# A change to a kernel

A Trainium2 kernel in Tile. Each change is traced through the code before it is run; then its result is given, and at the end why.

## The inputs

From the reference program:

~~~python
D_MODEL = 2048
BATCH = 1
SEQ = 128
DEPTH = 1
DEC_BATCH = 1
DEC_SEQ = 512
PAST_LEN = 128
GRID_W = 64
MLA_HEADS = 8
QK_NOPE = 128
QK_ROPE = 64
V_HEAD = 128
Q_LORA = 512
KV_LORA = 256
MLA_WIDTH = MLA_HEADS * V_HEAD
ROPE_AXIS_FREQS = QK_ROPE // 4
ROPE_THETA = 10000.0
Q_BLOCK = 128
RWKV_HEADS = 16
RWKV_HEAD = 64
RWKV_WIDTH = RWKV_HEADS * RWKV_HEAD
DECAY_LORA = 64
ICLR_LORA = 64
GATE_LORA = 128
MIX_WIDTH = MLA_WIDTH + RWKV_WIDTH
OFF_KV = Q_LORA
OFF_KR = OFF_KV + KV_LORA
OFF_RW = OFF_KR + QK_ROPE
RW_COLS = 3 * RWKV_WIDTH + DECAY_LORA + ICLR_LORA + GATE_LORA
IN_COLS = OFF_RW + RW_COLS
D_FF = ((8 * D_MODEL + 3 * 256 - 1) // (3 * 256)) * 256
LN_EPS = 1e-5
RMS_EPS = 1e-6
GN_EPS = 64e-5
ALPHA = (2.0 * DEPTH) ** 0.25
BETA = (8.0 * DEPTH) ** -0.25
kernel_name = "hymba_mla_rwkv7_flow_step"
F32 = jnp.float32
~~~

The reference program's inputs, by name, type and shape:

~~~text
x_prompt: float32 [1, 128, 2048]
x_sample: float32 [1, 512, 2048]
cache_ckv: float32 [1, 1, 128, 256]
cache_krope: float32 [1, 1, 128, 64]
state_wkv_fwd: float32 [1, 1, 16, 64, 64]
state_wkv_bwd: float32 [1, 1, 16, 64, 64]
c: float32 [1, 2048]
c_ctx: float32 [2048]
w_mod: float32 [1, 2048, 12288]
b_mod: float32 [1, 12288]
w_in: float32 [1, 2048, 4160]
q_norm_g: float32 [1, 512]
kv_norm_g: float32 [1, 256]
w_uq: float32 [1, 512, 1536]
w_uk: float32 [1, 256, 1024]
w_uv: float32 [1, 256, 1024]
tok_shift_mu: float32 [1, 3328]
w0_fwd: float32 [1, 1024]
w_up_fwd: float32 [1, 64, 1024]
a0_fwd: float32 [1, 1024]
a_up_fwd: float32 [1, 64, 1024]
w0_bwd: float32 [1, 1024]
w_up_bwd: float32 [1, 64, 1024]
a0_bwd: float32 [1, 1024]
a_up_bwd: float32 [1, 64, 1024]
g_up: float32 [1, 128, 1024]
k_k: float32 [1, 1024]
k_a: float32 [1, 1024]
r_k: float32 [1, 1024]
gn_g: float32 [1, 1024]
gn_b: float32 [1, 1024]
w_out: float32 [1, 2048, 2048]
ln1_g: float32 [1, 2048]
ln1_b: float32 [1, 2048]
w_ffn_gate: float32 [1, 2048, 5632]
w_ffn_up: float32 [1, 2048, 5632]
w_ffn_down: float32 [1, 5632, 2048]
ln2_g: float32 [1, 2048]
ln2_b: float32 [1, 2048]
~~~

## The kernel

This version passes the check below. Parts that the changes do not touch are left out, as marked.

~~~python
import math
from contextlib import ExitStack
import concourse.bass as bass
import concourse.tile as tile
from concourse import mybir
from concourse._compat import with_exitstack
F32 = mybir.dt.float32
F32R = mybir.dt.float32r
AF = mybir.ActivationFunctionType
ALU = mybir.AluOpType
AX = mybir.AxisListType
PSUM = bass.MemoryType.PSUM
P = 128
NS = 512
NP = 128
NT = NS + NP
HN = NT // 2
NK = NT + NP
HK = NK // 2
D = 2048
KT = D // P
# ... lines 22 to 39 left out
CST = {}
_off = 0
for _n, _w in (("ident", 128), ("gmask", 128), ("lmask", 32), ("par", 2), ("blk", 128), ("cen", 128), ("blk2", 2), ("sel", 2),
               ("ones", 1), ("rst", 384), ("rot", 128)):
    CST[_n] = (_off, _w)
# ... lines 45 to 48 left out
N_W = 6
N_RAW = 3
# ... lines 51 to 57 left out
RANK_S = 1
# ... lines 59 to 62 left out
HOPS = ({"load": 3.73, "pow": 3.84, "kk": 1.18, "dec": 1.25, "prep": 1.68, "vr": 2.17, "tv": 0.36, "bk": 0.36, "gram": 1.35,
         "inv": 12.0, "d32": 1.2, "d32b": 1.92, "d64": 1.44, "d64b": 1.44, "x": 0.48, "s": 0.85, "p": 0.72,
         "bon0": 0.92, "bon": 0.36, "cen0": 0.0, "cen": 0.36, "ysq": 0.28, "pow2": 3.84, "gup0": 0.0, "gup": 0.36,
         "wm": 5.98, "ev": 1.0, "sq": 3.77},
        {"load": 3.69, "pow": 2.76, "kk": 0.42, "dec": 1.0, "prep": 3.6, "vr": 1.2, "tv": 0.85, "bk": 0.54, "gram": 1.35,
         "inv": 14.0, "d32": 1.51, "d32b": 1.96, "d64": 1.3, "d64b": 1.44, "x": 0.61, "s": 0.85, "p": 0.72,
         "bon0": 0.94, "bon": 0.36, "cen0": 0.0, "cen": 0.51, "ysq": 0.71, "pow2": 3.84, "gup0": 0.0, "gup": 0.36,
         "rms": 2.33, "krs": 7.15, "rope": 0.6, "sc": 0.0, "turn": 0.0, "val": 0.0})
N_WS = 2
ATT_POS = 23
N_A = 18
N_K = 12
N_F = 63
N_Q = 4
N_R = 10
NORM0 = "V"
NORM1 = "V"
N_PRE = 6
DONE0 = 0
E_OFF = 1
SP_END = 12
DONE1 = 0
LAST = 6
N_BOTH = 3
NORM3 = "V"
class Tensor:
    def __init__(self, eng):
        self.eng, self.now = eng, 0.0
    def matmul(self, out, lhsT, rhs, start, stop, share=1.0):
        n = 1
        for s in rhs.shape[1:]:
            n *= s
        k, m = lhsT.shape[0], lhsT.shape[-1]
        if rhs.dtype == F32R and n >= 256:
            t = n
        else:
            t = 4 * max(n, 16) * (0.25 if m <= 32 and n > 64 else 0.7 if m <= 32 else 0.8 if m <= 64 else 1.0)
        self.now += share * t / 2400.0
        self.eng.matmul(out, lhsT, rhs, start=start, stop=stop)
    def transpose(self, out, x, ident):
        self.now += 0.11
        self.eng.transpose(out, x, ident)
# ... lines 105 to 107 left out
class Jobs:
    def __init__(self, pe):
        self.pe, self.live = pe, []
    def spawn(self, gen, rank):
        job = Job(gen, rank)
        job.ready = self.pe.now
        self.live.append(job)
# ... lines 115 to 133 left out
def step_kernel(ctx: ExitStack, tc: tile.TileContext, a: dict, o: dict, upto: int = 99, npairs: int = NPAIR, dbg=None):
    nc = tc.nc
    HOP = dict(HOPS[0])
    V, A, G, DMA = nc.vector, nc.scalar, nc.gpsimd, nc.sync
    T = Tensor(nc.tensor)
    cp = ctx.enter_context(tc.tile_pool(name="cp", bufs=1))
    sctx = ExitStack()
    sp = sctx.enter_context(tc.tile_pool(name="sp", bufs=1))
    acc_ps = sctx.enter_context(tc.tile_pool(name="accps", bufs=2, space=PSUM))
    m_ps = sctx.enter_context(tc.tile_pool(name="mps", bufs=3, space=PSUM))
    dram = ctx.enter_context(tc.tile_pool(name="dram", bufs=1, space=bass.MemoryType.DRAM))
    uid = [0]
    def nm(s):
        uid[0] += 1
        return f"{s}_{uid[0]}"
    def tile_(name, n, tag, bufs, dtype=F32):
        return sp.tile([P, n], dtype, tag=tag, name=nm(name), bufs=bufs)
    rctx = ExitStack()
    rp = rctx.enter_context(tc.tile_pool(name="rp", bufs=1))
    def rtile(name, n, tag, bufs, dtype=F32):
        return rp.tile([P, n], dtype, tag=tag, name=nm(name), bufs=bufs)
    def slot(name, dtype=F32):
# ... lines 156 to 166 left out
    def xps():
        return m_ps.tile([P, 512], F32, tag="x", name=nm("x"), bufs=1)
    vec = cp.tile([P, NV], F32, name="vec")
    DMA.dma_start(out=vec, in_=a["vecs"])
    cst = sp.tile([P, CST["rot"][0]], F32, name="cst")
    DMA.dma_start(out=cst, in_=a["consts"][:, :CST["rot"][0]])
    def vcol(name, i=0, n=1):
        return vec[:, VEC[name][0] + i: VEC[name][0] + i + n]
    def con(name):
        return cst[:, CST[name][0]: CST[name][0] + CST[name][1]]
    ident = con("ident")
    mhalf = cp.tile([P, 16], F32, name="mhalf")
    G.memset(mhalf, -0.5)
    def tt(eng, out, x, y, op):
        eng.tensor_tensor(out=out, in0=x, in1=y, op=op)
# ... lines 182 to 187 left out
        V.scalar_tensor_tensor(out=out, in0=x, scalar=s, in1=y, op0=op0, op1=op1)
    def act(out, x, f, bias=0.0, scale=1.0):
        A.activation(out, x, f, bias=bias, scale=scale)
# ... lines 191 to 200 left out
    def load_raw(src):
        raw = tile_("raw", 512, "raw", N_RAW)[:, :src.shape[-1]]
        DMA.dma_start(out=raw, in_=src)
        return raw
    def split_w(r):
# ... lines 206 to 209 left out
        tt(V, lo, r, hi.bitcast(F32), ALU.subtract)
        return hi, lo
    def split_x(x, mk, n=NT):
        hi, lo = mk("xh", F32R), mk("xl", F32R)
        A.copy(hi[:, :n], x)
        tt(V, lo[:, :n], x, hi[:, :n].bitcast(F32), ALU.subtract)
        return hi, lo
    def mm3(ps, w, cols, x, first, last):
        (wh, wl), (xh, xl) = w, x
        for i, (ww, xx) in enumerate(((wh, xh), (wh, xl), (wl, xh))):
# ... lines 220 to 227 left out
    class Weights:
        def __init__(self, srcs):
            self.srcs = iter(srcs)
            self.raw, self.ahead = None, None
            self.get()
            self.get()
        def get(self):
            w, self.ahead = self.ahead, None if self.raw is None else split_w(self.raw)
            src = next(self.srcs, None)
            self.raw = None if src is None else load_raw(src)
            return w
    def big(ps, ws, xs):
        for g in range(len(xs) // 4):
            yield from granule(ps, ws.get(), g, xs)
    def tiles(srcs, n, g0=0):
        return (src[g0 + g] for src in srcs for g in range(n))
    def run(gen):
        for _ in gen:
# ... lines 246 to 252 left out
    def wmod_first(n, c0, w):
        m = 1024 // w
        held = []
        for k in range(0, KT, m):
            raw = rtile("wm", 2 * NT, "w", N_W)[:, :1024].rearrange("p (k c) -> p k c", k=m)
            DMA.dma_start(out=raw, in_=a["w_mod"][n, k: k + m, :, c0: c0 + w].rearrange("k p c -> p k c"))
            held += [raw[:, j] for j in range(m)]
# ... lines 260 to 263 left out
    def wmod_ahead(n):
        for k in range(0, KT, 4):
            raw = hp.tile([P, 2048], F32, tag="wm4", name=nm("wm4"), bufs=1).rearrange("p (k c) -> p k c", k=4)
            DMA.dma_start(out=raw, in_=a["w_mod"][n, k: k + 4].rearrange("k p c -> p k c"))
            yield HOP["wm"]
            for j in range(4):
                yield raw[:, j]
    def wmod_chunk(n, raws, c0=0, w=512):
        ps = xps()
        kt = 0
        for raw in raws:
            if isinstance(raw, float):
                yield raw
                continue
            g = kt % 4
            T.matmul(ps[32 * g: 32 * g + 32, :w], cs[:, 2 * kt: 2 * kt + 32], raw, start=kt < 4, stop=kt >= 12)
            kt += 1
        ev = edge("ev")
        V.tensor_copy(ev[:, :w], ps[:, :w])
        yield HOP["ev"]
        p2 = xps()
        nb = w // P
        for b in range(nb):
            T.matmul(p2[:, 2 * b: 2 * b + 2], ev[:, b * P: b * P + P], con("sel"), start=True, stop=True)
# ... lines 288 to 304 left out
    hp = hctx.enter_context(tc.tile_pool(name="hp", bufs=1))
    ct = hp.tile([P, KT, 2], F32, name="ct")
    DMA.dma_start(out=ct, in_=a["cT"])
    cs = hp.tile([P, 2 * KT + 30], F32, name="cs")
    G.memset(cs, 0.0)
    ctt = hp.tile([P, KT, 2], F32, name="ctt")
    act(ctt, ct, AF.Tanh, scale=0.5)
    ts(V, ctt, ctt, 0.5, 0.5)
    tt(V, cs[:, :2 * KT], ctt.rearrange("p k c -> p (k c)"), ct.rearrange("p k c -> p (k c)"), ALU.mult)
    def hslot(name, dtype=F32):
        return hp.tile([P, NT], dtype, tag="hs", name=nm(name), bufs=32)
    rkv_d = [[dram.tile([P, NT], F32, name=f"rkv{i}{j}") for j in range(3)] for i in range(npairs)]
    att_d = [dram.tile([P, NT], F32, name=f"att{j}") for j in range(7)]
    mix_d = [dram.tile([P, NT], F32, name=f"mix{j}") for j in range(16)]
    def long(name):
        return rtile(name, 2 * NT, "w", N_W)
    def token_shift(p0, p1, mi, mk=edge):
        u, t, s = mk("u"), mk("t"), mk("us")
        G.memset(u[:, 0:1], 0.0)
        G.memset(u[:, 513:514], 0.0)
        G.memset(u[:, 642:643], 0.0)
# ... lines 326 to 328 left out
        tt(G, t[:, :641], u[:, 0:641], u[:, 2:643], ALU.add)
# ... lines 330 to 337 left out
    part = [slot("part") for _ in range(N_PART)]
    jobs = Jobs(T)
    order = ExitStack()
    order.enter_context(tc.manual_schedule(engines={mybir.EngineType.PE}))
    def first_mods():
        for k0, nk in GROUPS:
# ... lines 344 to 346 left out
            for kt in range(k0, k0 + nk):
                x, h = slot("x"), edge("h")
                DMA.dma_start(out=x, in_=a["xT"][kt])
                h1.append(modulate(x, h, hslot, 0, 1, kt))
# ... lines 351 to 357 left out
    def low_rank():
        for cols, t in token_shift(ps0[:, 0, :HN], ps0[:, 1, :HN], 0):
# ... lines 360 to 367 left out
            tt(V, xl[0:64, cols], t[0:64], xw[0:64, cols].bitcast(F32), ALU.subtract)
            tt(V, xl[64:128, cols], t[64:128], xa[64:128, cols].bitcast(F32), ALU.subtract)
# ... lines 370 to 374 left out
    def first_tiles():
        fs = (0, *range(2, 2 + N_PART), 1)
        ws = Weights(a["w_in"][f, k0 // 4][:, k0 % 4 * P: (k0 % 4 + nk) * P] for k0, nk in GROUPS for f in fs)
        for k0, nk in GROUPS:
            last = k0 + nk == KT
# ... lines 380 to 382 left out
            for f in fs:
                w = ws.get()
                if f < 2:
                    for k in range(nk):
                        kt = k0 + k
                        yield from mm3((ps0, ps1)[f], w, k * P, h1[kt], kt == 0, kt == KT - 1)
# ... lines 389 to 408 left out
        fs = list(range(2 + N_PART, ATT_POS)) + list(range(26, 30)) + list(range(ATT_POS, 26)) + list(range(30, 33))
# ... lines 410 to 511 left out
        ps = mps()
# ... lines 513 to 531 left out
        ps = bank()
# ... lines 533 to 560 left out
    def rwkv_load(i):
        sh = {"carry": rtile("cy", 2 * C, "cy", 1)}
        raw = load_raw(a["lora"][i])
        lw = sh["lw"] = rtile("lw", 512, "lw", 1, F32R)
        A.copy(lw, raw)
        for r_, c_ in ((slice(64, 128), slice(0, 256)), (slice(0, 64), slice(256, 512))):
# ... lines 567 to 577 left out
        for (c0, w), ps in zip(SPL, spread(rn, 2)):
# ... lines 579 to 582 left out
    def rwkv_decays(i, j, sh):
        k, kk, lw, ks = (sh[n] for n in ("k", "kk", "lw", "ks"))
        ld, ta = slot("ld"), slot("ta")
        for g, sg_ in enumerate(SEG):
# ... lines 587 to 608 left out
        for g, sg_ in enumerate(SEG):
            stt(nb[:, sg_], ta[:, sg_], 1.0, turn(kk[:, sg_], g, j), ALU.add, ALU.mult)
        ts(V, ta, ta, ka_h[:, i: i + 1], ka_c[:, i: i + 1])
        for g, sg_ in enumerate(SEG):
            tt(V, ta[:, sg_], ta[:, sg_], turn(k[:, sg_], g, j), ALU.mult)
        for g, sg_ in enumerate(SEG):
            n_ = ks[:, sg_]
            src = turn(ta[:, sg_], g, j)
            if j == 0:
                A.copy(n_, src)
            else:
                tt(G, n_, n_, src, ALU.add)
        return dict(ld=ld, ta=ta, dd=dd, nb=nb, dc=dc)
    def rwkv_prep(i, j, sh, u):
# ... lines 623 to 625 left out
        pr = u["pr"] = [wide("pr") for _ in range(2)]
        dd5 = ch(dd)
        for h in range(2):
# ... lines 629 to 631 left out
            for g, es in enumerate(CHS):
# ... lines 633 to 637 left out
                tt(G, pr[h][rh, es, 1, :], rv_, dd5[rh, es, :], ALU.mult)
# ... lines 639 to 641 left out
    def rwkv_turned(i, j, sh, u):
        nk, cy = u["nk"], sh["carry"]
        sv_, bk = u["sv"], u["bk"]
        for h in range(2):
            if j == 0:
                for d, q in ((0, 0), (1, 6)):
                    DMA.dma_start(out=sv_[rows(h), q, h, :], in_=a["states"][d, i, rows(h)])
                G.memset(sv_[rows(h), 4, h, :], 0.0)
            else:
                G.tensor_copy(sv_[rows(h), 2:7:4, h, :], cy[rows(h)].rearrange("p (d v) -> p d v", v=C))
                G.memset(sv_[rows(h), 0, h, :], 0.0)
        yield 0.4
        for e0, n in EG:
            ps = mps()
            for e in range(n):
                T.transpose(ps[:, e * P: e * P + P], nk[:, e0 + e].rearrange("p b t -> p (b t)"), ident)
            A.copy(bk[:, e0: e0 + n].rearrange("p c b t -> p (c b t)"), ps[:, :n * P])
            yield HOP["bk"]
    def rwkv_grams(i, j, sh, u):
        nk, pr, v = u["nk"], u["pr"], sh["v"]
        sv_, zv, u["bk"] = u["sv"], u["zv"], _ = wide("sv"), wide("zv"), wide("bk")
        mab, mrb = u["mab"], u["mrb"] = ch(slot("mab")), ch(slot("mrb"))
        def values(g):
# ... lines 665 to 667 left out
            for c in range(w_ // C):
                for h in range(2):
                    T.matmul(ps[hrow(h), cc(c)], src[rows(h), cc(c)], ident[rows(h), rows(h)], start=True, stop=True)
# ... lines 671 to 673 left out
        for n_, (e0, n) in enumerate(EG):
# ... lines 675 to 688 left out
            if n_:
                values(n_ - 1)
            yield 2 * HOP["gram"]
    EG = ((0, 4), (4, 4), (8, 2))
    def rwkv_chain(i, j, sh, u):
# ... lines 694 to 697 left out
            sh["fs"] = rtile("fs", 2 * C, "fs", 2)
            sh["y"] = slot("y")
        y, fs = sh["y"], sh["fs"]
# ... lines 701 to 712 left out
        def outputs(e):
# ... lines 714 to 716 left out
            for l, q in enumerate(qs_):
# ... lines 718 to 720 left out
            for l, q in enumerate(qs_):
# ... lines 722 to 724 left out
            for l, q in enumerate(qs_):
# ... lines 726 to 731 left out
        for e in range(4):
            qs_ = lanes(e)
            px = mps()
            for l, q in enumerate(qs_):
# ... lines 736 to 741 left out
            for h in range(2):
                rh = rows(h)
                if 0 in ls:
                    tt(G, lane2(sd, h), both(sv_, h, e), dc[rh, first[0] + e: first[1] + e + 1: gap].unsqueeze(2).broadcast_to([C, 2, C]),
                       ALU.mult)
                if 2 in ls:
                    ts(G, sd[rh, cc(2)], sv_[rh, qs_[2], h, :], dc[rh, qs_[2]: qs_[2] + 1])
# ... lines 749 to 753 left out
            for l, q in enumerate(qs_):
# ... lines 755 to 790 left out
    def rwkv_post(i, sh):
        ks, y = sh["ks"], sh["y"]
        gw = rtile("gw", P, "gw", 1)
        DMA.dma_start(out=gw, in_=a["g_up"][i])
        ysq, sg = slot("ysq"), slot("sg")
        DMA.dma_start(out=sg, in_=sg_d)
# ... lines 797 to 807 left out
        for (c0, w), ps in zip(SPL, spread(rn, 2)):
            tt(V, y[:, c0: c0 + w], y[:, c0: c0 + w], ps[:, :w], ALU.mult)
        act(y, y, AF.Identity, bias=vcol("gnb", i), scale=vcol("gng", i))
        tt(G, y, y, ks, ALU.add)
# ... lines 812 to 817 left out
        for out, src in ((slice(0, 256), slice(0, 256)), (slice(256, NS), slice(384, NT)), (slice(NS, NT), slice(256, 384))):
            DMA.dma_start(out=mix_d[8 + i][:, out], in_=y[:, src])
    def rwkv():
# ... lines 821 to 836 left out
        for i in range(npairs):
            for j in range(2):
# ... lines 839 to 841 left out
                side = jobs.spawn(beside_second(i, sh) if j else beside_first(i, sh, last), RANK_S)
# ... lines 843 to 846 left out
                yield side
                if side.result:
                    sh, u = side.result
# ... lines 850 to 865 left out
    if upto < 3:
        jobs.run()
        order.close()
        if dbg and "rw" in dbg:
            t = edge("dbg")
            DMA.dma_start(out=t[:, :NT], in_=mix_d[8])
            DMA.dma_start(out=dbg["rw"], in_=t[:, :NT])
        rctx.close()
        return
    HOP.update(HOPS[1])
    SCALE = 1.0 / math.sqrt(192.0)
    actx = ExitStack()
    ap_ = actx.enter_context(tc.tile_pool(name="ap", bufs=1, reuse_waits="tile"))
    def aslot(name, dtype=F32):
        return ap_.tile([P, NT], dtype, tag="as", name=nm(name), bufs=N_A)
    def kslot(name, dtype=F32):
        return ap_.tile([P, NK], dtype, tag="ak", name=nm(name), bufs=N_K)
    def rms(j0, n, gname, mk):
        raw = []
        for j in range(n):
            t = mk("araw")
            DMA.dma_start(out=t[:, :NT], in_=att_d[j0 + j])
            raw.append(t)
        yield HOP["rms"]
        pss = spread(rms_s[:, 0:5] if j0 == 0 else rms_s[:, 5:10], 1, acc())
        for j in range(n):
            for (c0, w), ps in zip(SPL, pss):
                stt(raw[j][:, c0: c0 + w], raw[j][:, c0: c0 + w], vcol(gname, j), ps[:, :w], ALU.mult, ALU.mult)
        return raw
    def attention():
        qn = [split_x(t, aslot) for t in (yield from rms(0, 4, "qg", aslot))]
        ckv = yield from rms(4, 2, "kvg", kslot)
        cks = []
        for j in range(2):
            c = ckv[j]
            A.copy(c[:, NT:NK], c[:, NS:NT])
            DMA.dma_start(out=o["ckv"][j], in_=c[:, NT:NK])
            DMA.dma_start(out=c[:, NS:NT], in_=a["ckv_c"][:, j, :])
            hi, lo = kslot("ch", F32R), kslot("cl", F32R)
            A.copy(hi, c)
            tt(V, lo, c, hi.bitcast(F32), ALU.subtract)
            cks.append((hi, lo))
        del ckv, c
        cosn, sinn = edge("cos"), edge("sin")
        DMA.dma_start(out=cosn[:, :NS], in_=a["rope"][0])
        DMA.dma_start(out=sinn[:, :NS], in_=a["rope"][1])
        rot = ap_.tile([P, P], F32, name="rot")
        DMA.dma_start(out=rot, in_=a["consts"][:, CST["rot"][0]:])
        def rope(x):
            ps = mps()
            T.matmul(ps, rot, x[:, :NS], start=True, stop=True)
            t = aslot("rp")
            tt(V, t[:, :NS], ps, sinn[:, :NS], ALU.mult)
            tt(G, x[:, :NS], x[:, :NS], cosn[:, :NS], ALU.mult)
            tt(V, x[:, :NS], x[:, :NS], t[:, :NS], ALU.add)
        krs = kslot("krs")
        DMA.dma_start(out=krs[:, :NS], in_=att_d[6][:, :NS])
        DMA.dma_start(out=krs[:, NS:NT], in_=a["kr_c"])
        DMA.dma_start(out=krs[:, NT:NK], in_=att_d[6][:, NS:NT])
        DMA.dma_start(out=o["krope"], in_=krs[0:64, NT:NK])
# ... lines 926 to 928 left out
        krl = [kslot("krl", F32R) for _ in range(2)]
        A.copy(krh, krs)
        for h in range(2):
            G.memset(krl[h][rows(1 - h)].bitcast(F32), 0.0)
            tt(V, krl[h][rows(h)], krs[rows(h)], krh[rows(h)].bitcast(F32), ALU.subtract)
# ... lines 934 to 937 left out
        def uq():
            ps = acc()
            w = aw.get()
# ... lines 941 to 943 left out
        def rope_part():
            ps = yield from uq()
            q = aslot("qr")
# ... lines 947 to 949 left out
            t = aslot("qt")
            for h in range(2):
                DMA.dma_start(out=t[rows(1 - h)], in_=q[rows(h)])
            hi = aslot("qi", F32R)
            A.copy(hi, t)
            out = [aslot("qx", F32R) for _ in range(2)]
            for h in range(2):
                A.copy(out[h][rows(h)], q[rows(h)])
                ro = rows(1 - h)
                tt(V, out[h][ro], t[ro], hi[ro].bitcast(F32), ALU.subtract)
            return out
        def nope_part():
            ps = yield from uq()
            hi, lo = aslot("qh", F32R), aslot("ql", F32R)
            act(sv(hi), pv(ps), AF.Copy, scale=SCALE)
            stt(sv(lo), pv(ps), SCALE, sv(hi).bitcast(F32), ALU.mult, ALU.subtract)
            return hi, lo
        def keys():
            wh, wl = aw.get()
            ps = acc()
            for k in range(2):
                xh, xl_ = cks[k]
                for i, (w, x) in enumerate(((wh, xh), (wh, xl_), (wl, xh))):
# ... lines 973 to 978 left out
            tt(V, kv(lo), ps[:, :, :HK], kv(hi).bitcast(F32), ALU.subtract)
            return hi, lo
        def values_of_pair():
            wh, wl = aw.get()
            vs = [kslot("vS"), kslot("vS")]
            for c0, n in ((0, 4), (4, 2)):
                ps = acc()
                for c in range(n):
                    i = 0
                    for k in range(2):
                        ws_ = slice(256 * k, 256 * k + 256)
                        ks_ = slice((c0 + c) * P, (c0 + c) * P + P)
                        for x, w in ((cks[k][0], wh), (cks[k][1], wh), (cks[k][0], wl)):
# ... lines 992 to 1006 left out
        def prepare(hd):
            if hd % 2 == 0:
                qx = yield from rope_part()
                vs = yield from values_of_pair()
            else:
                qx, vs = (heads[hd - 1][n] for n in ("qx", "vs"))
# ... lines 1013 to 1015 left out
            heads[hd] = dict(q=q, qx=qx, k=k, vs=vs, vS=vs[hd % 2], out=aslot("att"))
        def product(ps, hd, qs, ks):
            hh = heads[hd]
            (qh, ql), (kh, kl), qx = hh["q"], hh["k"], hh["qx"][hd % 2]
            for l, r, n in ((qh[:, qs], kh[:, ks], 0), (qh[:, qs], kl[:, ks], 1), (ql[:, qs], kh[:, ks], 2),
                            (qx[:, qs], krh[:, ks], 3), (qx[:, qs], krl[hd % 2][:, ks], 4)):
                T.matmul(ps, l, r, start=n == 0, stop=n == 4)
        def scores(hd, qb):
            ps = acc()
            for hf in range(2):
                product(ps[:, hf, :HN], hd, slice(qb * P, qb * P + P), slice(hf * HN, hf * HN + HN))
                yield 0.0
            p = aslot("P")
            rc = softmax(pv(ps), sv(p))
            ts(G, p, p, rc, 0.0)
            return p
        def prompt_scores(hd):
            hh = heads[hd]
            ps = mps()
            product(ps[:, :2 * P], hd, slice(NS, NT), slice(NS, NK))
            ps = ps[:, P:]
            p = hh["pp"] = ap_.tile([P, 2 * P], F32, tag="pp", name=nm("pp"), bufs=1)
            rc = softmax(ps[:, :P].unsqueeze(1), p[:, :P].unsqueeze(1))
            ts(G, p[:, :P], p[:, :P], rc, 0.0)
        def prompt_turn(hd):
            p = heads[hd]["pp"]
            ps = mps()
            T.transpose(ps[:, :P], p[:, :P], ident)
            A.copy(p[:, P:2 * P], ps[:, :P])
        def prompt_values(hd):
            hh = heads[hd]
            ps = mps()
            T.matmul(ps[:, :P], hh["vS"][:, NT:NK], hh["pp"][:, P:2 * P], start=True, stop=True)
            A.copy(hh["out"][:, NS:NT], ps[:, :P])
        def turned(p):
            pt = aslot("PT")
            pp = acc()
            for h_, (c0, w) in enumerate(SPL):
                for c in range(w // P):
                    T.transpose(pp[:, h_, c * P: c * P + P], p[:, c0 + c * P: c0 + c * P + P], ident)
            for h_, (c0, w) in enumerate(SPL):
                (V.tensor_copy if h_ else A.copy)(pt[:, c0: c0 + w], pp[:, h_, :w])
            return pt
        def values(hd, qb, pt):
            hh = heads[hd]
            qs = slice(qb * P, qb * P + P)
            if qb == 0:
                hh["po"] = xps()
            for c in range(5):
                T.matmul(hh["po"][:, qs], hh["vS"][:, c * P: c * P + P], pt[:, c * P: c * P + P], start=c == 0, stop=c == 4)
            if qb == 3:
                A.copy(hh["out"][:, :NS], hh["po"])
                DMA.dma_start(out=mix_d[hd], in_=hh["out"])
        yield from prepare(0)
        ps_ = [(yield from scores(0, 0)), (yield from scores(0, 1))]
        for n in range(32):
            hd, qb = divmod(n, 4)
            yield 3.0 if n + 2 >= 32 else HOP["turn"]
            pt = turned(ps_.pop(0))
            yield 0.0
            if qb == 1 and hd < 7:
                yield from prepare(hd + 1)
            if n + 2 < 32:
                ps_.append((yield from scores(*divmod(n + 2, 4))))
            if qb < 3:
                (prompt_scores, prompt_turn, prompt_values)[qb](hd)
            yield 1.5 if n + 2 >= 32 else HOP["val"]
            values(hd, qb, pt)
            yield 0.0
    jobs.spawn(attention(), RANK_A)
    jobs.run()
    order.close()
    actx.close()
    rctx.close()
    if dbg and "mix" in dbg:
        for j in range(16):
            t = edge("dbg")
            DMA.dma_start(out=t[:, :NT], in_=mix_d[j])
            DMA.dma_start(out=dbg["mix"][j], in_=t[:, :NT])
    sctx.close()
    if upto < 4:
        return
    fp = ctx.enter_context(tc.tile_pool(name="fp", bufs=1, reuse_waits="tile"))
    b_ps = ctx.enter_context(tc.tile_pool(name="bps", bufs=8, space=PSUM, reuse_waits="tile"))
    def ftile(name, n, tag, bufs, dtype=F32):
        return fp.tile([P, n], dtype, tag=tag, name=nm(name), bufs=bufs)
    def fslot(name, dtype=F32):
        return ftile(name, NT, "fs", N_F, dtype)
    def tmp(name, dtype=F32):
        return ftile(name, HN, "ev", 8, dtype)
    def bank():
        return b_ps.tile([P, 512], F32, tag="b", name=nm("b"))
    idn = fp.tile([P, P], F32, name="idn")
    DMA.dma_start(out=idn, in_=a["consts"][:, CST["ident"][0]: CST["ident"][0] + P])
    one = fp.tile([P, P], F32, name="one")
    G.memset(one, 1.0)
    H1, H2 = slice(0, HN), slice(HN, NT)
    def split_to(x, hi, lo):
        A.copy(hi, x)
        tt(V, lo, x, hi.bitcast(F32), ALU.subtract)
    def operands(n, first, eng=V, early=None):
        out = [None] * n
        def second(b1, b2, e=None):
            if e:
                p1, h2_, l2_ = e
                tt(V, b1[:, H1], b1[:, H2], b1[:, H1], ALU.subtract)
                split_to(b2[:, H2], h2_[:, H2], l2_[:, H2])
            else:
                p1, h2_, l2_ = fslot("p1", F32R), fslot("p2", F32R), fslot("p2", F32R)
                split_to(b1[:, H1], p1[:, H1], p1[:, H2])
                tt(G, b1[:, H1], b1[:, H2], b1[:, H1], ALU.subtract)
                split_to(b2, h2_, l2_)
            tt(V, b1[:, H2], b2[:, H2], b1[:, H2], ALU.subtract)
            return b1, b2, p1, h2_, l2_
        def third(b1, b2, p1, h2_, l2_):
            ht, lt, hu, lu = fslot("t1", F32R), fslot("t1", F32R), fslot("t2", F32R), fslot("t2", F32R)
            split_to(b1, ht, lt)
            tt(eng, b2[:, H2], b2[:, H2], b1[:, H1], ALU.subtract)
            tt(eng, b2[:, H1], b2[:, H1], b2[:, H2], ALU.subtract)
# ... lines 1135 to 1146 left out
    class Quads:
        def __init__(self, gen):
            self.gen = gen(self)
            self.buf, self.beside, self.first = [], None, []
            for _ in range(N_Q - 1):
                self.push()
        def push(self):
            u = next(self.gen, None)
            if u is not None:
                self.buf.append(u)
            if self.beside:
                self.beside.step()
        def get(self):
            self.push()
            return self.buf.pop(0)
        def load(self, src):
            w = src.shape[-1]
            raw = ftile("raw", 512, "raw", N_R)[:, :w]
            DMA.dma_start(out=raw, in_=src)
            return raw
        def split(self, r):
            w = r.shape[-1]
            hi, lo = ftile("qh", 512, "qh", N_Q, F32R)[:, :w], ftile("ql", 512, "ql", N_Q, F32R)[:, :w]
            split_to(r, hi, lo)
            return hi, lo
        def plain(self, srcs):
            raw, self.first = self.first, []
            for src in srcs:
                raw.append(self.load(src))
                if len(raw) > 4:
                    yield self.split(raw.pop(0))
            for r in raw:
                yield self.split(r)
        def units(self, pairs, begun, follow):
            nxt = None
            for n, src in enumerate(pairs):
# ... lines 1183 to 1190 left out
                def ahead(k):
# ... lines 1192 to 1194 left out
                    elif follow:
                        self.first.append(self.load(follow.pop(0)))
                for g in gs:
                    if n >= begun:
                        yield self.split(q[0, g])
                for g in gs:
                    s3 = ftile("raw", 512, "raw", N_R)[:, :src.shape[-1]]
                    tt(G, s3, q[0, g], q[2, g], ALU.subtract)
# ... lines 1203 to 1206 left out
                for g in gs:
                    tt(V, q[0, g], q[2, g], q[0, g], ALU.subtract)
# ... lines 1209 to 1214 left out
                for g in gs:
                    if n >= begun:
                        yield self.split(q[1, g])
                    tt(G, q[1, g], q[1, g], q.pop((0, g)), ALU.subtract)
# ... lines 1219 to 1222 left out
    def product(qs, ops, ng, m):
        npr = len(ops) // ng
        ps = bank()[:, :HN]
        for g in range(ng):
            wh, wl = qs.get()
            for k in range(npr):
                i_ = g * npr + k
                xh, xl_ = ops.operand(i_, m) if isinstance(ops, Fetch) else ops[i_][m]
                cs_ = slice(k * P, k * P + P)
                for i, (w, x) in enumerate(((wh, xh), (wh, xl_), (wl, xh))):
                    T.matmul(ps, w[:, cs_], x, start=i + k + g == 0, stop=i == 2 and k == npr - 1 and g == ng - 1)
        return ps
    def begin(qs, ops, ng, out, u1):
        A.copy(u1, product(qs, ops, ng, 1))
        out(0, 0, product(qs, ops, ng, 2), u1)
    def strassen(qs, ops, ng, out, u1=None, beside=None):
        bk = {}
        for m in [m for m in ORDER if m > 2 or u1 is None]:
            ps = bk[m] = product(qs, ops, ng, m)
# ... lines 1242 to 1254 left out
    def plain(qs, ops, ng, halves, out, beside=()):
        npr = len(ops) // ng
        for m in range(2):
            ps = [bank()[:, :HN] for _ in halves]
            for q in range(2):
                for g in range(ng):
                    wh, wl = qs.get()
                    for k in range(npr):
                        cs_ = slice(k * P, k * P + P)
                        for t, n in zip(ps, halves):
                            xh, xl_ = ops.plain(g * npr + k, q, n)
                            for i, (w, x) in enumerate(((wh, xh), (wh, xl_), (wl, xh))):
                                T.matmul(t, w[:, cs_], x, start=q + g + k + i == 0,
# ... lines 1268 to 1281 left out
    class Norm:
# ... lines 1283 to 1287 left out
        def add(self, z, later=None, eng=G):
            z = z[:, self.cols]
            if self.c is None:
                self.c, self.s1, self.s2 = (r[:, self.cols] for r in self.rooms or [fslot(n_) for n_ in ("nc", "ns1", "ns2")])
                for c in range(0, self.w, HN):
                    ps = bank()
                    T.matmul(ps[:, :HN], one, z[:, c: c + HN], start=True, stop=True)
                    act(self.c[:, c: c + HN], ps[:, :HN], AF.Copy, scale=1.0 / P)
                tt(V, self.s1, z, self.c, ALU.subtract)
                act(self.s2, self.s1, AF.Square)
            else:
                d, q = self.temp("nd"), self.temp("nq")
                tt(V, d, z, self.c, ALU.subtract)
# ... lines 1301 to 1304 left out
                else:
                    later.append(lambda: tt(V, self.s2, self.s2, q, ALU.add))
        def total(self):
            ps = bank()[:, :self.w]
            T.matmul(ps, one, self.s1, start=True, stop=True)
            return ps
        def sums(self, total=None):
            p = self.p
            out = bank(), bank()
            for ps, sq in zip(out, (self.s1, self.s2)):
                for c in range(5):
                    T.matmul(ps[:p, c: c + 1], sq[:, c * p: c * p + p], one[:, 0:1], start=True, stop=True)
            ps = self.total() if total is None else total
            self.mean = self.s1
            stt(self.mean, ps, -1.0 / D, self.c, ALU.mult, ALU.subtract)
            return out
        def stats(self, a1, a2, eps):
            p = self.p
            m1, m2, v, rs = (ftile(n_, 8, "st", 8)[:p, :5] for n_ in ("m1", "m2", "v", "rs"))
            ts(V, m1, a1[:p, :5], -1.0 / D, 0.0)
            tt(V, m2, m1, m1, ALU.mult)
            stt(v, a2[:p, :5], 1.0 / D, m2, ALU.mult, ALU.subtract)
            ts(V, v, v, 1.0, eps)
            tt(G, rs, v, mhalf[:p, :5], ALU.pow)
            return rs
        def spread(self, rs):
            p, self.rstd = self.p, self.s2
            ps = bank()
            for q in range(5):
                T.matmul(ps[:, q * p: q * p + p], rs[:, q: q + 1].broadcast_to([p, P]), idn[:p, :p], start=True, stop=True)
# ... lines 1335 to 1337 left out
        def apply(self, z, how):
            z = z[:, self.cols]
            if how != "T":
                tt(G if how == "G" else V, z, z, self.mean, ALU.add)
                tt(V, z, z, self.rstd, ALU.mult)
                return
            for c in range(0, self.w, HN):
                hs = slice(c, c + HN)
                ps = bank()[:, :HN]
                T.matmul(ps, idn, z[:, hs], start=True, stop=False)
                T.matmul(ps, one[0:1, :], self.mean[0:1, hs], start=False, stop=True)
                tt(V, z[:, hs], ps, self.rstd[:, hs], ALU.mult)
    NF2 = NFF // 2
    h_d = [[dram.tile([P, NT], F32, name=f"hd{j}{n}") for n in range(7)] for j in range(NF2)]
    z_d = [[dram.tile([P, NT], F32, name=f"zd{c}{j}") for j in range(16)] for c in range(5)]
    w_pairs = []
    for j in range(NF2):
        w_pairs += [a["w_gate"][j], a["w_up"][j]]
    w_pairs += [a["w_down4"][j][:, c: c + 1] for c in range(4) for j in range(8)]
    w_pairs += [a["w_down"][j] for j in range(8)]
    def sequence(q):
        def granules():
            for n in range(2):
                for f in range(KT):
                    for g in range(4):
                        for j in range(4) if n + f == 0 else ():
                            if j == 1:
                                yield a["w_out"][f][g]
                            mixed(4 * g + j, 0)
                        if n + f:
                            yield a["w_out"][f][g]
            for w in w_pairs[:N_PRE]:
                for k in range(2):
                    for g in range(2):
                        yield w[k, g]
        yield from q.plain(granules())
        last = [w[k, g] for w in w_pairs[-8:] + w_pairs[N_BOTH - 8:] for k in range(4) for g in range(2)]
        yield from q.units(w_pairs[:-8], N_PRE, last)
        yield from q.plain(last)
    def loaded(src, name):
        t = fslot(name)
        DMA.dma_start(out=t, in_=src)
# ... lines 1380 to 1386 left out
    def hidden(f, n):
        z = z1[f]
        norms[n].apply(z, (NORM0, NORM1)[n][f % len((NORM0, NORM1)[n])])
        hs = (H1, H2)[n]
        DMA.dma_start(out=z_d[0][f][:, hs], in_=z[:, hs])
        if dbg and "x2" in dbg:
            t = tmp("dbg")
            act(t, z[:, hs], AF.Identity, bias=vcol("ln1b", f), scale=vcol("ln1g", f))
            DMA.dma_start(out=dbg["x2"][f][:, hs], in_=t)
        for o_, w, cnd in ((0, 192, 0), (192, 128, 1)) if n else ((0, HN, 0),):
            zz = z[:, n * HN + o_: n * HN + o_ + w]
            act(zz, zz, AF.Identity, bias=hb[:, f, cnd: cnd + 1], scale=hg[:, f, cnd: cnd + 1])
    ms = [[], []]
    def mixed(j, n):
        x, t = tmp("mx"), fslot("mh", F32R)
        DMA.dma_start(out=x, in_=mix_d[j][:, (H1, H2)[n]])
        split_to(x, t[:, H1], t[:, H2])
        ms[n].append(t)
    loads = ExitStack()
    loads.enter_context(tc.manual_schedule(engines={mybir.EngineType.SP}))
    qs = Quads(sequence)
    z1, early = [], []
    norms = [Norm(n * HN, HN, 64) for n in range(2)]
    def first_half(i):
        p1, h2_, l2_ = fslot("p1", F32R), fslot("p2", F32R), fslot("p2", F32R)
        for f, hi, lo in ((2 * i, p1[:, H1], p1[:, H2]), (2 * i + 1, h2_[:, H1], l2_[:, H1])):
            hidden(f, 0)
            split_to(z1[f][:, H1], hi, lo)
        early.append((p1, h2_, l2_))
    for n in range(2):
        if n:
            ms[0].clear()
        for f in range(KT):
            if n == 0:
                z1.append(fslot("z"))
                if f == 0:
                    rooms = [fslot(n_) for n_ in ("nc", "ns1", "ns2")]
                    for t in norms:
                        t.rooms = rooms
            z = z1[f]
            hs = (H1, H2)[n]
            DMA.dma_start(out=z[:, hs], in_=a["xT"][f][:, hs])
            ps = bank()
            for g in range(4):
                wh, wl = qs.get()
                for k in range(4):
                    x = ms[n][4 * g + k]
                    cs_ = slice(k * P, k * P + P)
                    for i, (w, hl) in enumerate(((wh, H1), (wh, H2), (wl, H1))):
                        T.matmul(ps[:, :HN], w[:, cs_], x[:, hl], start=g + k + i == 0, stop=g * k * i == 18)
            for o_, w, cnd in ((0, 192, 0), (192, 128, 1)) if n else ((0, HN, 0),):
                zz = z[:, n * HN + o_: n * HN + o_ + w]
                stt(zz, ps[:, o_: o_ + w], mcol(2, f, cnd), zz, ALU.mult, ALU.add)
            if n == 0:
                mixed(f, 1)
            if f:
                for t in z1[:2] if f == 1 else z1[f: f + 1]:
                    norms[n].add(t)
            if n == 0 and f == SP_END:
                loads.close()
            if n and f == DONE0:
                norms[0].done(LN_EPS / ALPHA ** 2)
            if n and f >= E_OFF and (f - E_OFF) % 2 == 0:
# ... lines 1450 to 1452 left out
    ms.clear()
# ... lines 1454 to 1465 left out
    def up(s):
        def out(m, n, ps, u):
            t, c = s[m][:, n * HN: n * HN + HN], tmp("c")
            tt(V, c, ps, u, ALU.add)
            tt(G, t, t, c, ALU.mult)
        return out
    def stored(i, b1, b2):
        def put(n, x, hi, lo):
            split_to(x, hi, lo)
            for q, t in enumerate((hi, lo)):
# ... lines 1476 to 1483 left out
        DMA.dma_start(out=h_d[i][0], in_=p1.bitcast(F32))
        tt(G, b1[:, H1], b1[:, H2], b1[:, H1], ALU.subtract)
        yield
        put(5, b2, fslot("p2", F32R), fslot("p2", F32R))
        tt(G, b1[:, H2], b2[:, H2], b1[:, H2], ALU.subtract)
# ... lines 1489 to 1491 left out
        tt(G, b2[:, H2], b2[:, H2], b1[:, H1], ALU.subtract)
        yield
        tt(G, b2[:, H1], b2[:, H1], b2[:, H2], ALU.subtract)
        yield
        put(3, b2, fslot("t2", F32R), fslot("t2", F32R))
    class Fetch:
        def __init__(self, k0, n):
            self.k0, self.t, self.room, self.count = k0, [[None] * 7 for _ in range(n)], 0, 0
# ... lines 1500 to 1524 left out
        def released(self, n):
            self.every = 1
            for m in ORDER:
                self.room += n * {1: 1, 5: 2, 4: 2, 3: 2}.get(m, 0)
                yield
    begun, beside = [], None
    ops = [{1: (e[0][:, H1], e[0][:, H2]), 2: (e[1][:, H1], e[2][:, H1])} for e in early]
    for w in range(N_PRE):
        if w % 2 == 0:
            s, u1 = [fslot("s"), fslot("s")], fslot("u1")
            begun.append((s, u1))
        begin(qs, ops, 2, (gate, up)[w % 2](s), u1[:, (H1, H2)[w % 2]])
# ... lines 1537 to 1542 left out
    loads = ExitStack()
    fetch = Fetch(0, 4)
    for j in range(NF2):
        if j == NF2 - 1:
            loads.enter_context(tc.manual_schedule(engines={mybir.EngineType.SP}))
        s, u1 = begun.pop(0) if begun else ([fslot("s"), fslot("s")], None)
        for w, out in enumerate((gate(s), up(s))):
            if w and j == NF2 - 1:
                qs.beside, beside = fetch, fetch.released(8)
            strassen(qs, ops, 2, out, None if u1 is None else u1[:, (H1, H2)[w]], beside=beside)
            if w == 0:
                for _ in beside or ():
# ... lines 1555 to 1559 left out
    rooms = [fslot(n_) for n_ in ("nc", "ns1", "ns2")]
# ... lines 1561 to 1565 left out
        DMA.dma_start(out=o["yT"][f][:, hs], in_=z[:, hs])
# ... lines 1567 to 1592 left out
    for c, (npr, ng) in enumerate(sizes):
        ops, k0 = fetch, k0 + npr
        fetch = qs.beside = Fetch(k0, sizes[c + 1][0]) if c < 4 else None
        if c == 4:
            break
        for j in range(8):
            if j == (1 if c else 3):
                fetch.room = N_F - 7 * npr - 7
            z = ahead.pop((c, j))
            beside = moved(c, j, npr)
            strassen(qs, ops, ng, gated(5, 2 * j, z), beside=beside)
            for _ in beside:
# ... lines 1605 to 1612 left out
    for j in range(8):
        if j == 1:
            loads.close()
# ... lines 1616 to 1620 left out
        plain(qs, ops, ng, (1, 0) if j < N_BOTH else (1,), gated(5, 2 * j, z))
# ... lines 1622 to 1627 left out
    order.enter_context(tc.manual_schedule(engines={mybir.EngineType.PE, mybir.EngineType.DVE}))
# ... lines 1629 to 1643 left out
    for j in range(N_BOTH, 8):
        plain(qs, ops, ng, (0,), gated(5, 2 * j, z1[2 * j: 2 * j + 2]), beside)
        for z in z1[2 * j: 2 * j + 2]:
            norms[0].add(z, later, V if j == 7 else G)
# ... lines 1648 to 1654 left out
    for f in range(KT):
        z = z1[f][:, H1]
        if f % 3 < 2:
            tt(V, z, z, last.mean, ALU.add)
            centred.append(z)
            continue
        ps = bank()[:, :HN]
        T.matmul(ps, idn, z, start=True, stop=False)
        T.matmul(ps, one[0:1, :], last.mean[0:1, :], start=False, stop=True)
        centred.append(ps)
        if f == 2:
            last.spread(rs)
    for f in range(KT):
# ... lines 1668 to 1673 left out
        DMA.dma_start(out=o["yT"][f][:, H1], in_=z)
    order.close()
def _constants():
    import numpy as np
    c = np.zeros((P, NC_), np.float32)
    def put(name, m):
        c[:, CST[name][0]: CST[name][0] + CST[name][1]] = m
    put("ident", np.eye(P))
# ... lines 1682 to 1687 left out
    hd = np.arange(P) // 64
    blk = (hd[:, None] == hd[None, :]).astype(np.float32)
    put("blk", blk)
    put("cen", np.eye(P) - blk / 64)
    put("blk2", np.stack([hd == 0, hd == 1], 1))
# ... lines 1693 to 1710 left out
def _layout(x):
# ... lines 1712 to 1716 left out
    out["xT"] = ca(xa.T.reshape(KT, P, NT))
    out["cT"] = ca(np.stack([g["c"][0], g["c_ctx"]], 1).reshape(KT, P, 2).transpose(1, 0, 2))
    out["w_mod"] = ca(g["w_mod"][0].reshape(KT, P, 24, 512).transpose(2, 0, 1, 3))
# ... lines 1720 to 1759 left out
    out["w_out"] = ftiles(g["w_out"][0])
# ... lines 1761 to 1788 left out
~~~

## The check

Each version is built for the chip and then run in the instruction-level simulator with its race detector on. The run must end, and the outputs must be finite and agree with the reference within bounds. A version can fail by a data race, a semaphore race, a deadlock, NaN or inf, wrong values, a read of memory that it has not written, or a refusal by the build. The simulator fills memory that was never written with NaN and refuses most reads of bytes that still belong to an earlier tile. Tile gives a tile its slot at its first write; tiles of one tag take their slots in the order in which the code first writes them, while other ready work may be reordered; a deadlock over slots is found when the kernel is built. The race detector takes semaphore waits and drains, with what follows from them, as order. Queue order serves between TensorE's matmuls and transposes, except in the row-tile case below; on another engine it does not order a compute instruction's write after an earlier compute instruction's read, whatever the distance. It also counts as data races, when nothing orders them, two engines on one PSUM bank and 32-partition quadrant, reads included; two matmuls from different row tiles of one tiling mode into one bank and quadrant; and two Pool instructions in which different Q7 cores both read or both write the same 16 partitions, the cores being counted from each operand's start partition. A wait on an engine's compute instruction covers its earlier compute instructions. Most reads of SBUF or PSUM bytes last written under another tensor's name are refused, padding included.

## Change 1, to the kernel above

~~~diff
--- before.py
+++ after.py
@@ -72,7 +72,7 @@
 ATT_POS = 23
 N_A = 18
 N_K = 12
-N_F = 63
+N_F = 62
 N_Q = 4
 N_R = 10
 NORM0 = "V"
~~~

### Trace

1. The diff has one hunk. `N_F = 63` becomes `N_F = 62`. It alters the `bufs` of tag `fs` in pool `fp`, through `fslot`, and the value in `fetch.room = N_F - 7 * npr - 7`. No shape, PSUM bank, semaphore or operand is written differently.

2. Space: a slot is NT = 640 fp32, or 2560 bytes per partition. The tag falls from 161280 to 158720 bytes, so space cannot be the problem. The question is how many `fs` tiles must hold a slot at once.

3. Attention output loop, n = 0. `z1` grows to 16, `ms[0]` has 16 `mh`, `ms[1]` grows to 16, and `rooms` takes 3. That is 51 at f = 15, below 62.

4. Same loop, n = 1. `ms[0].clear()` drops 16. `first_half(i)` makes `p1, p2, p2` for i = 0..7, which is 24. At the end the count is 16 z + 16 mh + 3 rooms + 24 = 59. This still fits, as far as the printed lines show.

5. Operands of the first FFN product. For each of 8 pairs, `early` holds 3 tiles (`p1`, `h2_`, `l2_`). `third` adds `ht, lt, hu, lu`, which is 4 more. Seven half-width operands with hi and lo fill exactly 7 slots, so eight pairs take 56. Are any dropped early? `strassen(qs, ops, 2, ...)` runs for j = 0..NF2-1. D_FF = 5632, so NF2 comes to 22 at 128 columns per tile. When `begun` is empty, `u1` is None and the loop takes every m in ORDER, 1 and 2 included. All 56 therefore stay needed beyond j = 2.

6. Tiles begun ahead: `for w in range(N_PRE)` with N_PRE = 6 makes `s, u1 = [fslot("s"), fslot("s")], fslot("u1")` at w = 0, 2, 4. Counted as created, that is 9, and 56 + 9 = 65, above even the old 63. The passing code must then hold fewer.

7. Correction to step 6: a slot is given at first write. `begin` writes `u1` and calls `out(0, 0, ...)`, which in the printed `up` addresses `s[0][:, :HN]`. So `s[1]` has no slot yet. Three begun entries hold `s[0]` and `u1`, 6 slots, giving 56 + 6 = 62.

8. Trip j = 0: `begun.pop(0)` gives s and u1. The gate strassen forms the remaining quadrants, and row m = 1 goes to `s[1]`, its first write. At that point 56 operands, three `s[0]`, three `u1` and one `s[1]` make 63. The old constant is met exactly. With 62, `s[1]` of j = 0 has no slot once the operands are complete.

9. Could an operand be delayed instead? The m > 2 products of j = 0 need all the later operands. If `s[1]` is written first, the last `t2` lacks a slot instead, and the next products need it.

10. Could another tile free a slot? `s[0]` and `u1` of j = 1 and 2 are consumed only by later products. `u1` of j = 0 is used in its H2 half by the up strassen, after gate. In `up`, `tt(G, t, t, c, ALU.mult)` reads the gate value in `s[1]`. The blocked gate results occupy banks from the 8 in `bps`. A release of `u1` by up would have to pass the blocked gate evacuation. Lines 1242 to 1254 are left out, so whether some reordering escapes is not printed.

11. `z1` tiles: the hidden values are stored by `DMA.dma_start(out=z_d[0][f][:, hs], ...)`, so they need not remain live beside the 56. If they lingered, the count would only rise.

12. Down projection: with npr = 4, the old room was 63 - 28 - 7 = 28, exactly the next 4 pairs times 7. It becomes 27, so one operand tile falls outside the prefetch room. `Fetch` is mostly left out (1500 to 1524), so the consequence is open. It is met later than step 8.

13. Data hazards: a slot hand-over follows tile releases with waits, so a smaller `bufs` gives no unordered access. No value changes, so wrong values or NaN have no source in the diff.

14. Weighing: the 63-slot live set at j = 0 comes first and equals the old constant, with the room of 28 as a second exact fit. With 62 slots, the first write of `s[1]` or of the last operand waits on a release that lies behind products needing it. The forecast is a slot deadlock at build, with the unprinted strassen lines as the remaining doubt.

Verdict before the run: it deadlocks (chance of passing: 13 in 100).

### Result

The version deadlocked.

~~~text
DeadlockException: Deadlock detected!
Tile t2_3443_21114 (needed by I-21120, InstTensorTensor from kernel.py::181) is waiting for a slot of tag 'fs' of pool 'fp' (bufs=62); all of that tag's slots are held by p1_3071_19149, p1_3104_19328, p1_3137_19507, p1_3170_19686, p1_3203_19865, p1_3236_20044, p1_3269_20223, p1_3302_20402, p2_3072_19150, p2_3073_19151, p2_3105_19329, p2_3106_19330, p2_3138_19508, p2_3139_19509, p2_3171_19687, p2_3172_19688, p2_3204_19866, p2_3205_19867, p2_3237_20045, p2_3238_20046, p2_3270_20224, p2_3271_20225, p2_3303_20403, p2_3304_20404, s_3305_20417, s_3345_20606, s_3377_20764, t1_3412_20967, t1_3413_2096 [cut]
Tile qh_3494_21397 (needed by I-21399, InstTensorCopy from kernel.py::1114) is waiting for a slot of tag 'qh' of pool 'fp' (bufs=4); all of that tag's slots are held by qh_3450_21158, qh_3457_21195, qh_3487_21360, qh_3491_21380.
Tile b_3505_21447 (needed by I-21452, InstMatmult from kernel.py::101) is waiting for a slot of tag 'b' of pool 'bps' (bufs=8); all of that tag's slots are held by b_3444_21121, b_3449_21156, b_3456_21194, b_3467_21244, b_3475_21285, b_3481_21323, b_3486_21358, b_3493_21396.
Tile raw_3509_21466 (needed by I-21467, InstDMACopy from kernel.py::1165) is waiting for a slot of tag 'raw' of pool 'fp' (bufs=10); all of that tag's slots are held by raw_3460_21213, raw_3470_21261, raw_3471_21263, raw_3489_21376, raw_3490_21378, raw_3496_21413, raw_3497_21415, raw_3498_21419, raw_3499_21421, raw_3508_21464.
If the tiles on a line above must be live at the same time, raise bufs= for their tag or give some of them another tag.
  line 1780, in kernel: with tile.TileContext(nc, schedule_with_timeline_sim=True) as tc:
~~~

## Why change 1 failed

Another version passed the same check. Against the failing version (the hunks that bear on the fault; 9 others are left out):

~~~diff
--- before.py
+++ after.py
@@ -72,7 +72,7 @@
 ATT_POS = 23
 N_A = 18
 N_K = 12
-N_F = 62
+N_F = 63
 N_Q = 4
 N_R = 10
 NORM0 = "V"
~~~

The rule, from the setup and the message, is that Tile stops the build when a tile waits for a slot whose holders are released only by work behind it. `N_F = 62` sets the slots of tag `fs`.

For the gate and up `strassen` calls of the FFN, eight pairs need 7 operand tiles each: `p1`, two `p2`, two `t1`, two `t2`, 56 in all. The message prints 8 `p1` and 16 `p2`. From `t1_3412` to the waiting `t2_3443` are 32 consecutive numbers, so the waiter is likely the last of the 32 t-tiles, with 31 held. The three begun outputs add `s_3305`, `s_3345`, `s_3377` and, from the code, three `u1`. That makes 24 + 31 + 6 = 61.

The 62nd holder lies in the cut part. It is likely the last pair's second `z`: the waiting subtract in `split_to` is `tt(V, lo, x, hi.bitcast(F32), ALU.subtract)`, and its source x, that pair's `b2` if the left-out lines of `third` split it as `put(3, b2, ...)` in `stored` does, stays live until it runs. The low half needs a 63rd slot.

Nothing frees one: the operands and begun tiles wait for products that need this low half or lie behind products that need it. The `b`, `qh` and `raw` waits are consistent with queues backing up behind it.

`N_F = 63` in the repair supplies the slot. The repair has other hunks, but the starting kernel differs from the failing version in this line alone, and it passed.

On a chip. The build stops while the instructions are being ordered, so no program exists and nothing reaches a chip.

The trace in hindsight. The forecast was right. Steps 5 to 7 decided it: 56 operands plus 6 begun tiles, read from the code, agree with the message.

The partner of the 63rd slot was wrong. Step 8, "56 operands, three `s[0]`, three `u1` and one `s[1]` make 63", misnames the first shortage: the last `t2` waits, and the printed, apparently sorted holders show three `s` tiles with no second one of any pair. Step 11, "they need not remain live beside the 56", is likely false for one tile: the pending subtract still reads its source, by the count a `z`.

Step 9 foresaw the waiting `t2`, though on the condition that `s[1]` came first. Step 10's doubt about an escape at `s[1]` is not settled by the deadlock, which came at the last `t2`. Step 12 rested on left-out `Fetch` lines and an assumed npr of 4; not run.

To carry over. When a tag's `bufs` is lowered, count its live tiles at the step that fills the last operand, including the source its pending split still reads and the outputs already begun, against the new count.
